# A change to a kernel

A Trainium2 kernel in raw Bass. Each change is traced through the code before it is run; then its result is given, and at the end why.

## The inputs

From the reference program:

~~~python
D_MODEL = 1024
BATCH = 1
SEQ = 512
DEPTH = 1
DEC_BATCH = 8
DEC_SEQ = 8
PAST_LEN = 4096
PAGE_SIZE = 128
N_HEADS = 8
HEAD_DIM = 64
D_ATTN = N_HEADS * HEAD_DIM
D_CONV = 512
CONV_W = 31
N_IDX_HEADS = 8
IDX_DIM = 32
TOPK_MAX = 256
D_FF = 2816
ROPE_THETA = 10000.0
EPS = 1e-6
Q_BLOCK = 128
IDX_W_SCALE = (N_IDX_HEADS * IDX_DIM) ** -0.5
SPLIT_SIZES = [D_CONV, D_CONV, D_ATTN, D_ATTN, D_ATTN, N_IDX_HEADS * IDX_DIM, IDX_DIM, N_IDX_HEADS, D_MODEL, D_MODEL]
P_IN = sum(SPLIT_SIZES)
SPLIT_AT = [int(i) for i in np.cumsum(SPLIT_SIZES)[:-1]]
kernel_name = "macaron_conv_dsa_hybrid_step"
_drawn_inputs = setup_inputs
def setup_inputs(seed: int = 0) -> dict:
    key = jax.random.key(seed)
    ks = jax.random.split(key, 32)
    n_pages = PAST_LEN // PAGE_SIZE
    n_phys = (DEC_BATCH * n_pages * 5) // 4
    def nrm(k, shape, scale):
        return jax.random.normal(k, shape, jnp.float32) * scale
    def gain(k, shape):
        return 1.0 + 0.05 * jax.random.normal(k, shape, jnp.float32)
    perm = jax.random.permutation(ks[6], n_phys)[:DEC_BATCH * n_pages]
    return {
        "x_prompt": nrm(ks[0], (BATCH, SEQ, D_MODEL), 1.0),
        "x_sample": nrm(ks[1], (DEC_BATCH, DEC_SEQ, D_MODEL), 1.0),
        "cache_k": nrm(ks[2], (DEPTH, n_phys, PAGE_SIZE, N_HEADS, HEAD_DIM), 1.0),
        "cache_v": nrm(ks[3], (DEPTH, n_phys, PAGE_SIZE, N_HEADS, HEAD_DIM), 1.0),
        "cache_idx_k": nrm(ks[4], (DEPTH, n_phys, PAGE_SIZE, IDX_DIM), 1.0),
        "state_conv": nrm(ks[5], (DEPTH, DEC_BATCH, CONV_W - 1, D_CONV), 0.5),
        "page_table": perm.reshape(DEC_BATCH, n_pages).astype(jnp.int32),
        "g_ffn1": gain(ks[7], (DEPTH, D_MODEL)),
        "w_ffn1_in": nrm(ks[8], (DEPTH, D_MODEL, 2 * D_FF), D_MODEL ** -0.5),
        "w_ffn1_out": nrm(ks[9], (DEPTH, D_FF, D_MODEL), D_FF ** -0.5),
        "g_mix": gain(ks[10], (DEPTH, D_MODEL)),
        "w_in": nrm(ks[11], (DEPTH, D_MODEL, P_IN), D_MODEL ** -0.5),
        "g_q": gain(ks[12], (DEPTH, HEAD_DIM)),
        "g_k": gain(ks[13], (DEPTH, HEAD_DIM)),
        "w_dw": nrm(ks[14], (DEPTH, CONV_W, D_CONV), CONV_W ** -0.5),
        "b_dw": nrm(ks[15], (DEPTH, D_CONV), 0.02),
        "g_cln": gain(ks[16], (DEPTH, D_CONV)),
        "b_cln": nrm(ks[17], (DEPTH, D_CONV), 0.02),
        "w_cout": nrm(ks[18], (DEPTH, D_CONV, D_MODEL), D_CONV ** -0.5),
        "w_aout": nrm(ks[19], (DEPTH, D_ATTN, D_MODEL), D_ATTN ** -0.5),
        "w_o": nrm(ks[20], (DEPTH, D_MODEL, D_MODEL), D_MODEL ** -0.5),
        "g_ffn2": gain(ks[21], (DEPTH, D_MODEL)),
        "w_ffn2_in": nrm(ks[22], (DEPTH, D_MODEL, 2 * D_FF), D_MODEL ** -0.5),
        "w_ffn2_out": nrm(ks[23], (DEPTH, D_FF, D_MODEL), D_FF ** -0.5),
    }
def setup_inputs(seed=0):
    import zlib
    import numpy as np
    out = dict(_drawn_inputs(seed))
    spreads = {}
    factors = {'g_q': 8.0, 'b_dw': 4.428, 'g_cln': 3.105, 'b_cln': 8.0, 'g_ffn2': 2.868}
    for name, (base, spread) in spreads.items():
        noise = np.random.default_rng([zlib.crc32(name.encode()), seed]).standard_normal(out[name].shape)
        drawn = base * np.exp(spread * noise) if base else spread * noise
        out[name] = __import__('jax').numpy.asarray(drawn.astype(out[name].dtype))
    for name, factor in factors.items():
        out[name] = (out[name] * factor).astype(out[name].dtype)
    return out
~~~

## The kernel

This version passes the check below. Parts that the changes do not touch are left out, as marked.

~~~python
from contextlib import ExitStack
import numpy as np
import concourse.bass as bass
from concourse import mybir
ALU = mybir.AluOpType
ACT = mybir.ActivationFunctionType
AX = mybir.AxisListType
F32 = mybir.dt.float32
F32R = mybir.dt.float32r
BF16 = mybir.dt.bfloat16
I32 = mybir.dt.int32
P = 128
D = 1024
SEQ, NSEQ, NEW = 512, 8, 8
NS = NSEQ * NEW
NT = NS + SEQ
HALF = NT // 2
KD = D // P
FF = 2816
KF = FF // P
H, HD = 8, 64
DA = H * HD
KA = DA // P
IH, ID = 8, 32
CW = 31
DC = 512
KC = DC // P
# ... lines 28 to 32 left out
EPS = 1e-6
# ... lines 34 to 48 left out
def constants():
# ... lines 50 to 56 left out
    for name, d in (("rope", HD), ("ropei", ID)):
        half = d // 2
# ... lines 59 to 61 left out
    half, seq, qry = p % 32 // 16, 2 * (p // 32) + p % 16 // 8, p % 8
# ... lines 63 to 85 left out
def hybrid_step(nc, inp, con, out):
    ctx = ExitStack()
    with ctx:
        base0 = 16512
        used = {}
        def place(off, items):
            res = []
            for name, shape, dt in items:
                size = int(np.prod(shape[1:])) * (2 if dt == BF16 else 4)
                size = (size + 31) // 32 * 32
                assert off + size <= 229344, (name, off, size)
                res.append(nc.alloc_sbuf_tensor_at(name, list(shape), dt, offset=off))
                used[name] = (off, size)
                off += size
            return res, off
        (xT, h_hi, h_lo, w_raw, w_hi, w_lo, rstd, ident, ones, g1c, gmc, g2c, causal, ptile), arena = place(base0, [
            ("xT", (P, KD, NT), F32), ("h_hi", (P, KD, NT), F32R), ("h_lo", (P, KD, NT), F32R),
            ("w_raw", (P, 2, 1024), F32), ("w_hi", (P, 2, 1024), F32R), ("w_lo", (P, 2, 1024), F32R),
            ("rstd", (P, NT), F32), ("ident", (P, P), F32), ("ones", (P, P), F32),
            ("g1c", (P, KD), F32), ("gmc", (P, KD), F32), ("g2c", (P, KD), F32), ("causal", (P, P), F32),
            ("ptile", (P, 2), I32)])
# ... lines 107 to 111 left out
        (a_hi, a_lo, silu_g, prod_t), _ = place(arena, [
            ("a_hi", (P, KF, NT), F32R), ("a_lo", (P, KF, NT), F32R), ("silu_g", (P, 2, NT), F32), ("prod_t", (P, 2, NT), F32)])
        (sq, hf, xnat), _ = place(arena, [("sq", (P, KD, NT), F32), ("hf", (P, 3, NT), F32), ("xnat", (P, TB, D), F32)])
        (vns, vnp, qTp, kTp, qTs, kTs, iT, wisc, S, attT, idxT), m1 = place(arena, [
            ("vns", (NS, DA), F32), ("vnp", (P, 4, DA), F32), ("qTp", (P, KA, SEQ), F32), ("kTp", (P, KA, SEQ), F32),
            ("qTs", (P, KA, NS), F32), ("kTs", (P, KA, NS), F32), ("iT", (P, 3, NT), F32),
            ("wisc", (P, TB, IH), F32), ("S", (P, WIDTH), F32), ("attT", (P, KA, NT), F32), ("idxT", (P, 2, NS), I32)])
        (ring,), _ = place(used["vnp"][0], [("ring", (P, RING, 1024), F32)])
        (a1h, silu1, prod1), e_ = place(used["vnp"][0], [("a1h", (P, 8, SEQ), F32R), ("silu1", (P, 2, SEQ), F32), ("prod1", (P, 2, SEQ), F32)])
        assert e_ <= used["qTs"][0]
        (a1l,), _ = place(m1, [("a1l", (P, 8, SEQ), F32R)])
        (xs, hTs, tmps), e_ = place(used["S"][0], [("xs", (NS, D), F32), ("hTs", (P, KD, NS), F32), ("tmps", (NS, 512), F32)])
        assert e_ <= used["attT"][0]
        (xnp,), _ = place(used["h_hi"][0], [("xnp", (P, 4, D), F32)])
        (sqp,), _ = place(used["h_lo"][0], [("sqp", (P, KD, SEQ), F32)])
        (hfp,), _ = place(used["w_hi"][0], [("hfp", (P, 3, SEQ), F32)])
        (sq1,), e_ = place(used["vnp"][0], [("sq1", (P, KD, SEQ), F32)])
        assert e_ <= used["qTs"][0]
        (idxs, iros, qks, rt1s, rt2s), _ = place(m1, [
            ("idxs", (NS, 1, NI), F32), ("iros", (NS, 1, 12, ID), F32), ("qks", (NS, 2, DA), F32),
            ("rt1s", (NS, 2, H, 32), F32), ("rt2s", (NS, 2, H, 32), F32)])
        (U_p, yacc), _ = place(m1, [("U_p", (P, KC, CW - 1 + SEQ), F32), ("yacc", (P, KC, NT), F32)])
        (rp,), e_ = place(used["yacc"][0], [("rp", (P, 4, SEQ), F32)])
        (idxn,), _ = place(used["yacc"][0], [("idxn", (P, 4, NI), F32)])
# ... lines 136 to 142 stand in the diff
        (ikn,), _ = place(m1, [("ikn", (P, PAGE * ID), F32)])
        (qn,), _ = place(used["kTp"][0], [("qn", (P, 4, DA), F32)])
        (rt1, rt2), _ = place(used["qTp"][0], [("rt1", (P, 4, H, 32), F32), ("rt2", (P, 4, H, 32), F32)])
        (qrep,), _ = place(used["S"][0], [("qrep", (NS, IH, 4, ID), F32)])
        (ikT, qbd, wst, relud), _ = place(m2, [
            ("ikT", (P, 2, 32, P), F32), ("qbd", (P, NSEQ, 2, P), F32), ("wst", (P, NSEQ, 2, 2, 32), F32), ("relud", (P, 4, 512), F32)])
        (a_s, aTs), _ = place(used["qbd"][0], [("a_s", (NS, FF), F32), ("aTs", (P, KF, NS), F32)])
        (hns,), _ = place(used["a_s"][0], [("hns", (NS, D), F32)])
        (EQ, CUM, SEL), _ = place(m2, [("EQ", (P, WIDTH), F32), ("CUM", (P, WIDTH), F32), ("SEL", (P, WIDTH), F32)])
        (permm, unperm, newmask, slotno, iTp, cnts, spread), lookups = place(used["attT"][0], [
            ("permm", (NS, P), F32), ("unperm", (P, NS), F32), ("newmask", (P, NS), F32), ("slotno", (NS, TOPK_S), F32),
            ("iTp", (P, 2, P), F32), ("cnts", (P, 8), F32), ("spread", (P, 2, 2, 2, 32), F32)])
        (RTi,), _ = place(used["S"][0], [("RTi", (P, 16, P), I32)])
        (adig, bdig, ohA, ohB), _ = place(m2, [
            ("adig", (P, 16, P), BF16), ("bdig", (P, 16, P), BF16), ("ohA", (P, 2, NPAGE, 16, 8), BF16), ("ohB", (P, 2, NPAGE, 16, 8), BF16)])
        (tmpi,), _ = place(used["ohA"][0], [("tmpi", (P, 16, P), I32)])
        (X, lblo, pgp), _ = place(used["ohB"][0] + used["ohB"][1], [("X", (P, NSEQ, P), F32), ("lblo", (P, 8, P), F32), ("pgp", (P, 64, 16), F32)])
        (bd,), _ = place(m2, [("bd", (P, P, 16), F32)])
        (dptb,), _ = place(used["ohA"][0] + used["tmpi"][1], [("dptb", (P, P, 16), F32)])
        (ptb, ptf, dpt, cend, prl, pgs), e_ = place(lookups, [
            ("ptb", (P, NSEQ * NPAGE), I32), ("ptf", (P, NSEQ * NPAGE), F32), ("dpt", (P, NSEQ * NPAGE), F32),
            ("cend", (P, 16), F32), ("prl", (P, 2, P), F32), ("pgs", (P, 2, NS), F32)])
        assert e_ <= used["attT"][0] + used["attT"][1]
        (kv, G, qb, kprod, sgb, U_s, nlog), _ = place(m2, [
            ("kv", (P, KV, 2, DA), F32), ("G", (P, 16, NS), F32), ("qb", (P, 4, DA), F32), ("kprod", (P, 2, DA), F32),
            ("sgb", (P, 2, NT), F32), ("U_s", (P, KC, NSEQ, CW - 1 + NEW), F32), ("nlog", (NS, H, NS), F32)])
        (L, zq), e_ = place(used["qb"][0], [("L", (NS, H, TOPK_S + NS), F32), ("zq", (P, 4, 2, 56), F32)])
        assert e_ <= used["sgb"][0]
        (pT, pnT, mz), e_ = place(used["L"][0], [("pT", (P, 2, H, NS), F32), ("pnT", (NS, H, NS), F32), ("mz", (P, 2, DA), F32)])
        assert e_ <= used["zq"][0]
        (conv_mean, ysq), _ = place(used["sgb"][0], [("conv_mean", (P, NT), F32), ("ysq", (P, KC, NT), F32)])
        (stn, unat), e_ = place(used["attT"][0], [("stn", (120, 2, DC), F32), ("unat", (P, 2, DC), F32)])
        assert e_ <= used["attT"][0] + used["attT"][1]
        (bias_new, m8, headmask, qsel), e_ = place(used["S"][0], [
            ("bias_new", (P, 3, SEQ), F32), ("m8", (P, 8), F32), ("headmask", (P, DA), F32), ("qsel", (P, 16), F32)])
        assert e_ <= used["attT"][0]
        (ropetp, ropeip, iro), e_ = place(used["attT"][0], [
            ("ropetp", (P, TB, HD), F32), ("ropeip", (P, TB, ID), F32), ("iro", (P, 4, 12, ID), F32)])
        assert e_ <= used["attT"][0] + used["attT"][1]
        (pTp, gpack), e_ = place(used["iT"][0], [("pTp", (P, 2, 4, P), F32), ("gpack", (P, KC, NS), F32)])
        assert e_ <= used["wisc"][0]
        (Lp, Pp, mzb), e_ = place(used["h_lo"][0], [("Lp", (P, 2, SEQ), F32), ("Pp", (P, 4, SEQ), F32), ("mzb", (P, 2, DA), F32)])
# ... lines 185 to 191 stand in the diff
        wi_dram = nc.dram_tensor("wi_scratch", (NS, IH), F32, kind="Internal").ap()
        gate_dram = nc.dram_tensor("gate_scratch", (8, P, 2 * NT), F32, kind="Internal").ap()
        sems = {}
        def S_(name):
            if name not in sems:
                sems[name] = ctx.enter_context(nc.semaphore(name))
            return sems[name]
# ... lines 199 to 204 left out
        UM = UA
        UO = UM + 8
        U2 = UO + 8
        C_FFN = 11 + 6
        ROOT = {"sample 1": 1, "prompt 1": 2, "sample 2": 3, "qk sample": 4, "prompt 2": 5, "q": 6, "k": 7, "conv": 8, "all 3": 9}
# ... lines 210 to 235 left out
        def pair_ps(half, m):
            return ps[:, 4 * half + 2 * m:4 * half + 2 * m + 2, 0:HALF]
        def halves(ap):
            return ap.rearrange("p (h n) -> p h n", h=2)
        win_v = inp["w_in"].rearrange("o (k p) n -> p (o k) n", p=P)
        @block.sync
        def _(sp):
            n_ring = [0]
            def stream(src):
                i = n_ring[0]
                n = src.shape[1] * src.shape[2]
                if i >= RING:
                    sp.wait_ge(S_("ring_used"), i - RING + 1)
                sp.dma_start(ring[:, i % RING, 0:n].rearrange("p (k n) -> p k n", k=src.shape[1]), src).then_inc(S_(f"ring{i % RING}"), 16)
                n_ring[0] += 1
            def load(u, src, slot, n):
                sp.wait_ge(S_("lo_ready"), u + 1)
                sp.sem_inc(S_("turns"), 1)
                dst = w_raw[:, slot, 0:n]
                sp.dma_start(dst.rearrange("p (k n) -> p k n", k=src.shape[1]), src).then_inc(S_(f"raw{slot}"), 16)
# ... lines 256 to 283 left out
            def query_load(n):
                if n >= 4:
                    sp.wait_ge(S_("kv_used"), n - 3)
                sp.dma_start(qb[:, n % 4, :], q_dram[n:n + 1, :].to_broadcast([P, DA])).then_inc(S_(f"qb{n % 4}"), 16)
            sent = [0]
            def queries(u):
                while sent[0] < NS and (u >= in_unit(9) + 4 if sent[0] < 4 else KEYS[sent[0] - 4] + 3 <= u):
                    if sent[0] == 0:
                        sp.wait_ge(S_("nat_stored"), 1)
                        sp.wait_ge(S_("idxT_ready"), 1)
# ... lines 294 to 307 left out
            def native_load(m, src, n):
                if m >= 6:
                    sp.wait_ge(S_("ring_used"), N_RING + m - 5)
                elif m in (1, 4):
                    sp.wait_ge(S_("lo_ready"), UA + (2 if m == 1 else 1))
                else:
                    sp.wait_ge(S_("unit_used"), UA + (1 if m in (0, 5) else 2))
                sp.dma_start(wn[:, SLOT[m % 6], 0:n].rearrange("p (k n) -> p k n", k=src.shape[1]), src).then_inc(S_(f"ring{(N_RING + m) % RING}"), 16)
# ... lines 316 to 319 left out
            for m in range(NB, NATIVE):
# ... lines 321 to 326 left out
                if n == 10:
                    sp.wait_ge(S_("qk_ready"), 3)
                    for b in range(4):
                        for key, src in (("k_", kn[:, b, :]), ("v_", vnp[:, b, :]), ("ik_", iro[:, b, 8, :])):
                            sp.dma_start(out[key + "prompt"][P * b:P * (b + 1)], src).then_inc(S_("kv_out"), 16)
                if n == 13:
                    sp.wait_ge(S_("kv_out"), 16 * 12)
                    for b in range(2):
                        sp.dma_start(stn[:, b, :], inp["state_conv"][0, 4 * b:4 * b + 4].rearrange("s t c -> (s t) c")).then_inc(S_("state_in"), 16)
# ... lines 336 to 349 stand in the diff
                    load(UO + 2 * i + j, vo[:, 4 * j:4 * j + 4, bass.ds(i * 256, 256)], j, 1024)
            ffn(U2, inp["w_ffn2_in"], inp["w_ffn2_out"])
            for tb in range(TB):
                sp.wait_ge(S_("y_ready"), 2 * (tb + 1))
                dst = out["y_sample"] if tb == 0 else out["y_prompt"][P * (tb - 1):P * tb]
                sp.dma_start(dst, xnat[0:NS if tb == 0 else P, tb, :]).then_inc(S_("y_out"), 16)
            sp.wait_ge(S_("y_out"), 16 * TB)
        @block.tensor
        def _(pe):
# ... lines 359 to 363 left out
            def unit(u, slot, x_hi, x_lo, kc0, nk, half, first, last, between=None):
                pe.wait_ge(S_("lo_ready"), u + 3)
                hi = w_hi[:, slot, 0:nk * 256].rearrange("p (k n) -> p k n", k=nk)
                lo = w_lo[:, slot, 0:nk * 256].rearrange("p (k n) -> p k n", k=nk)
                for m in range(2):
                    if m and between:
                        between()
                    for k in range(nk):
                        for w, x, fst in ((hi, x_hi, True), (hi, x_lo, False), (lo, x_hi, False)):
                            for hf_ in range(2):
                                mm = pe.matmul(ps[:, 4 * half + 2 * m + hf_, 0:HALF], w[:, k, m * P:(m + 1) * P],
                                               x[:, kc0 + k, hf_ * HALF:(hf_ + 1) * HALF],
                                               start=(first and k == 0 and fst), stop=(last and k == nk - 1 and w is lo))
                mm.then_inc(S_("unit_used"), 1)
            def norm_sums(n):
# ... lines 379 to 383 left out
                mm.then_inc(S_("sums_ready"), 1)
            def prompt_sums(n, bank, squares):
# ... lines 386 to 388 left out
                mm.then_inc(S_("sums_ready"), 1)
# ... lines 390 to 399 left out
            def prompt_unit(u, x_hi, x_lo, c0, kc0, nk, half, first, last):
# ... lines 401 to 408 left out
                mm.then_inc(S_("unit_used"), 1)
# ... lines 410 to 668 left out
            def mix_unit(n):
# ... lines 670 to 678 left out
                half = 1 if n in (2, 3, 6, 7) else 0
# ... lines 680 to 688 left out
            def values(b):
                g, r, a0 = b // 8, b % 8 // 2, 2 * (b % 2)
                if b % 8 < 2 and g >= 2:
                    pe.wait_ge(S_("mz_ready"), g - 1)
# ... lines 693 to 700 left out
                        if c == 1:
                            mm.then_inc(S_("pv_used"), 1)
            def group_out(g):
# ... lines 704 to 710 stand in the diff
                pe.wait_ge(S_("logits_ready"), NS + 1)
                pe.wait_ge(S_("u_ready"), 4)
                for h in range(H):
# ... lines 714 to 716 left out
            def probs_turn():
                pe.wait_ge(S_("shift_ready"), 2)
                for c in range(2):
                    for h in range(H):
                        pe.transpose(ps[:, 5 + c, h * NS:(h + 1) * NS], L[:, h, c * P:(c + 1) * P], ident[0:NS, 0:NS])
                for h in range(H):
# ... lines 723 to 732 stand in the diff
                for f in range(8):
                    if f >= 2:
                        pe.wait_ge(S_("qkT_evac"), f + 1)
                    for j in range(KA):
# ... lines 737 to 761 left out
            pe.wait_ge(S_("us_state"), 1 + 2 * KC)
            pe.wait_ge(S_("unat_evac"), 2)
            steps = [(b, h) for b in range(4) for h in range(H)]
            def plogits(i):
                b, h = steps[i]
                r = 64 * (h % 2)
                if i >= 2:
                    pe.wait_ge(S_("plog_used"), i - 1)
                pe.matmul(ps[:, i % 2, 0:P * (b + 1)], qTp[r:r + 64, h // 2, P * b:P * (b + 1)], kTp[r:r + 64, h // 2, 0:P * (b + 1)],
                          start=True, stop=True).then_inc(S_("plog_done"), 1)
            def pturn(i):
# ... lines 773 to 778 left out
                mm.then_inc(S_("pturn_done"), 1)
            def pvalue(i):
# ... lines 781 to 783 left out
                if i >= 4:
                    pe.wait_ge(S_("patt_evac"), i // 2 - 1)
                for kb in range(b + 1):
# ... lines 787 to 792 stand in the diff
                if 2 <= i <= len(steps) + 1:
                    pturn(i - 2)
                if i >= 3:
# ... lines 796 to 826 stand in the diff
            for tb in range(TB):
                n = NS if tb == 0 else P
                c0 = 0 if tb == 0 else NS + P * (tb - 1)
# ... lines 830 to 837 left out
        def _(act):
            own = [0]
            def link(ins):
                own[0] += 1
                ins.then_inc(S_("act_own"), 1)
            def settle():
                act.wait_ge(S_("act_own"), own[0])
            def split_hi(u, slot, n=1024, k=None):
                act.wait_ge(S_(f"raw{slot}"), 16 * (k + 1))
                act.wait_ge(S_("unit_used"), u + 1)
                act.activation(w_hi[:, slot, 0:n], w_raw[:, slot, 0:n], ACT.Copy).then_inc(S_("hi_ready"), 1)
# ... lines 849 to 851 left out
            def root(n):
                act.wait_ge(S_("ms_ready"), ROOT["all 3"])
                act.activation(rstd[:, :], rstd[:, :], ACT.Sqrt).then_inc(S_("root_ready"), 1)
                for k in range(KD):
                    act.wait_ge(S_("hf_ready"), KD * n + k + 1)
                    act.activation(h_hi[:, k, :], hf[:, k % 3, :], ACT.Copy).then_inc(S_("hhi_ready"), 1)
            def ffn(u0, ping0, f):
                with act.Fori(0, FF // 256) as i:
                    h0 = u0 // 2
                    split_hi(4 * i + (u0 + 1), 1, k=2 * i + h0)
                    split_hi(4 * i + (u0 + 2), 0, k=2 * i + (h0 + 1))
                    act.wait_ge(S_("unit_used"), 4 * i + (u0 + 4))
                    act.wait_ge(S_("prod_taken"), 2 * i + (22 * f + 1))
                    for m in range(2):
                        ins = act.activation(halves(silu_g[:, m, :]), pair_ps(0, m), ACT.Silu)
                        ins.then_inc(S_("silu_ready" if m == 0 else "ping_free"), 1)
                    split_hi(4 * i + (u0 + 3), 1, k=2 * i + (h0 + 1))
                    split_hi(4 * i + (u0 + 4), 0, k=2 * i + (h0 + 2))
                for i in range(2):
                    h0 = u0 // 2 + 22
# ... lines 872 to 880 left out
            def sample_norm(n):
                act.activation(hns[:, :], xs[:, :], ACT.Square, accum_out=small[0:NS, 48:49]).then_inc(S_("ssq_ready"), 1)
                act.wait_ge(S_("ms_ready"), ROOT[f"sample {n + 1}"])
# ... lines 884 to 888 left out
            def evac_a(t):
                c = 4 if t < 5 else 2
                act.wait_ge(S_("aT_done"), t + 1)
                act.activation(aTs[:, 4 * t:4 * t + c, :], ps[:, 4 + t % 2, 0:c * NS].rearrange("p (c n) -> p c n", c=c), ACT.Copy).then_inc(S_("aT_evac"), 1)
# ... lines 893 to 897 left out
            def prompt_norm(n, h_f):
                act.wait_ge(S_("ms_ready"), ROOT[f"prompt {n + 1}"])
# ... lines 900 to 1024 left out
            for i in range(8):
# ... lines 1026 to 1037 left out
                if i == 2:
                    act.wait_ge(S_("logitsT_done"), 2)
                    act.activation(pT[:, :, :, :], ps[:, 5:7, :].rearrange("p c (h q) -> p c h q", h=H), ACT.Copy).then_inc(S_("probsT_evac"), 1)
                    act.activation(pnT[:, :, :], ps[0:NS, 7, :].rearrange("p (h q) -> p h q", h=H), ACT.Copy).then_inc(S_("probsT_evac"), 1)
# ... lines 1042 to 1058 left out
            for b in range(2):
                act.wait_ge(S_("st_done"), b + 1)
                for j in range(KC):
                    act.activation(U_s[:, j, 4 * b:4 * b + 4, 0:CW - 1], ps[:, b, j * 120:(j + 1) * 120].rearrange("p (s t) -> p s t", s=4),
                                   ACT.Copy).then_inc(S_("us_state"), 1)
            act.wait_ge(S_("unat_done"), 1)
            act.activation(unat[:, 0, :], ps[:, 2, :], ACT.Copy).then_inc(S_("unat_evac"), 1)
            act.activation(unat[0:NS, 1, :], ps[0:NS, 3, :], ACT.Copy).then_inc(S_("unat_evac"), 1)
# ... lines 1067 to 1069 left out
            def pexp(i):
                b = i // H
                nk = P * (b + 1)
                act.wait_ge(S_("plog_used"), i + 1)
                if i >= 4:
                    act.wait_ge(S_("pturn_done"), i - 3)
                act.activation(Pp[:, i % 4, 0:nk], Lp[:, i % 2, 0:nk], ACT.Exp, scale=-1.0, bias=small[:, 52 + i % 4:53 + i % 4],
                               accum_out=small[:, 56 + i % 4:57 + i % 4]).then_inc(S_("pexp_ready"), 1)
            def pscale(i):
                nk = P * (i // H + 1)
                act.wait_ge(S_("psum_ready"), i + 1)
                act.activation(Pp[:, i % 4, 0:nk], Pp[:, i % 4, 0:nk], ACT.Copy, scale=small[:, 60 + i % 4:61 + i % 4]).then_inc(S_("pprob_ready"), 1)
            def pevac(i):
                b = i // H
                act.wait_ge(S_("pturn_done"), i + 1)
# ... lines 1085 to 1088 left out
            def pout(i):
                b, hp = i // 8, (i % 8) // 2
                act.wait_ge(S_("patt_done"), i + 1)
                act.activation(attT[:, hp, NS + P * b:NS + P * (b + 1)], ps[:, 6 + i // 2 % 2, 0:P], ACT.Copy).then_inc(S_("patt_evac"), 1)
# ... lines 1093 to 1100 left out
                if i >= 3 and (i - 3) % 2 == 1:
                    pout(i - 3)
                if i % 3 != 2 and 12 + 2 * (i // 3) + i % 3 < 32:
                    fill(12 + 2 * (i // 3) + i % 3)
# ... lines 1105 to 1119 stand in the diff
            root(2)
            ffn(U2, C_FFN, 1)
        @block.vector
        def _(dve):
            own = [0]
            def link(ins):
                own[0] += 1
                ins.then_inc(S_("dve_own"), 1)
                return ins
            def settle():
                dve.wait_ge(S_("dve_own"), own[0])
            def lk(ins):
                link(ins)
                settle()
# ... lines 1134 to 1137 left out
            def norm(n, gain):
                dve.wait_ge(S_("sums_ready"), 5)
                dve.tensor_scalar(halves(rstd[:, :]), ps[:, 0:2, 0:HALF], 1.0 / D, EPS, ALU.mult, ALU.add).then_inc(S_("ms_ready"), 1)
                dve.wait_ge(S_("root_ready"), ROOT["all 3"])
                lk(dve.reciprocal(rstd[:, :], rstd[:, :]))
                def low(k):
                    dve.wait_ge(S_("hhi_ready"), KD + 1 + k + 1)
                    dve.tensor_tensor(h_lo[:, k, :], hf[:, k % 3, :], h_hi[:, k, :].bitcast(F32), ALU.subtract).then_inc(S_("h_ready"), 1)
# ... lines 1146 to 1154 left out
            def ffn(u0, f):
                with dve.Fori(0, FF // 256) as i:
                    for j in range(1, 5):
                        split_lo(4 * i + (u0 + j), j % 2)
                    dve.wait_ge(S_("unit_used"), 4 * i + (u0 + 6))
                    dve.wait_ge(S_("ping_free"), i + (C_FFN + 1))
                    for m in range(2):
                        dve.tensor_tensor(halves(prod_t[:, m, :]), halves(silu_g[:, m, :]), pair_ps(1, m), ALU.mult).then_inc(S_("prod_taken"), 1)
                    dve.wait_ge(S_("prod_taken"), 2 * i + (22 * f + 3))
                    dve.sem_inc(S_("pong_free"), 1)
                    for m in range(2):
                        dve.tensor_copy(a_hi[:, bass.ds(2 * i + m, 1), :].rearrange("p o n -> p (o n)"), prod_t[:, m, :]).then_inc(S_("ahi_ready"), 1)
# ... lines 1167 to 1172 left out
                for i in range(2):
                    for half in range(2):
# ... lines 1175 to 1177 left out
                        dve.wait_ge(S_("unit_used"), 12 * i + (u0 + 44 + 6 * half + 5 + 3))
                        for m in range(2):
                            xm = halves(xT[:, 4 * i + 2 * half + m, :])
                            ins = dve.scalar_tensor_tensor(out=xm, in0=pair_ps(half, m), scalar=0.5, in1=xm, op0=ALU.mult, op1=ALU.add)
                            ins.then_inc(S_("x_updated" if m == 0 else ("ping_free" if half == 0 else "pong_free")), 1)
            dve.sem_inc(S_("lo_ready"), 2)
            dve.sem_inc(S_("unit_used"), 2)
            dve.sem_inc(S_("merge_free"), 2)
# ... lines 1186 to 1188 left out
            dve.memset(ones[:, :], 1.0).then_inc(S_("ones_ready"), 1)
            def sample_norm(n, gain, bank):
                dve.wait_ge(S_("ssq_ready"), n + 1)
                dve.tensor_scalar(small[0:NS, 49:50], small[0:NS, 48:49], 1.0 / D, EPS, ALU.mult, ALU.add).then_inc(S_("ms_ready"), 1)
# ... lines 1193 to 1215 left out
                dve.tensor_scalar(rstd[:, NS:NT], ps[:, bank, :], 1.0 / D, EPS, ALU.mult, ALU.add).then_inc(S_("ms_ready"), 1)
# ... lines 1217 to 1239 left out
            for hf_ in range(2):
# ... lines 1241 to 1243 left out
                ins = dve.scalar_tensor_tensor(out=xh, in0=tmps[:, :], scalar=0.5, in1=xh, op0=ALU.mult, op1=ALU.add)
# ... lines 1245 to 1343 left out
            def out_add(t, cg):
                dve.wait_ge(S_("unit_used"), out_unit(t, cg) + 4)
                for m in range(2):
                    xm = xT[:, 2 * cg + m, NS:NT]
                    ins = dve.scalar_tensor_tensor(out=xm, in0=ps[:, 2 * (cg % 2) + m, :], scalar=0.5, in1=xm, op0=ALU.mult, op1=ALU.add)
# ... lines 1349 to 1457 left out
            def onehot(s):
                if s >= 2:
                    dve.wait_ge(S_("onehot_used"), s - 1)
                for d in range(16):
# ... lines 1462 to 1466 left out
                    ins = dve.tensor_scalar(ob_, b_in, float(d), pcol[:, 0:1], ALU.is_equal, ALU.mult)
# ... lines 1468 to 1501 left out
            for c in range(2):
                ins = dve.scalar_tensor_tensor(out=idxT[:, c, :].rearrange("p (s q) -> p s q", s=NSEQ), in0=pgs[:, c, :].rearrange("p (s q) -> p s q", s=NSEQ),
# ... lines 1504 to 1538 left out
            dve.tensor_scalar(rstd[:, NS:NT], ps[:, 0, :], 1.0 / D, EPS, ALU.mult, ALU.add).then_inc(S_("ms_ready"), 1)
# ... lines 1540 to 1583 left out
            def prompt_qk(w):
# ... lines 1585 to 1589 left out
                dve.wait_ge(S_("root_ready"), ROOT["qk"[w]])
# ... lines 1591 to 1609 left out
            dve.tensor_tensor(L[:, :, :], L[:, :, :], mx.unsqueeze(2).to_broadcast([NS, H, TOPK_S + NS]), ALU.subtract).then_inc(S_("shift_ready"), 1)
# ... lines 1611 to 1617 left out
            def prompt_mask(b, n, t):
# ... lines 1619 to 1622 left out
                dve.tensor_tensor_reduce(Lp[:, n % 2, 0:nk], ps[:, n % 2, 0:nk], bias, -HD ** -0.5, -TAKEN,
                                         ALU.add, ALU.min, small[:, 52 + t:53 + t]).then_inc(S_("plog_used"), 1)
# ... lines 1625 to 1627 left out
            def own_heads(g):
# ... lines 1629 to 1631 left out
                dve.tensor_tensor((mz if g < 2 else mzb)[:, g % 2, :], ps[:, 4 + g % 2, :], headmask[:, :], ALU.mult).then_inc(S_("mz_ready"), 1)
            ys = yacc[:, :, 0:NS].rearrange("p k (s t) -> p k s t", s=NSEQ)
            def conv_tap(j):
                if j:
                    settle()
                for k in range(KC):
# ... lines 1638 to 1644 left out
                    else:
                        link(dve.scalar_tensor_tensor(out=yacc[:, k, NS:NT], in0=U_p[:, k, j:j + SEQ], scalar=wj, in1=yacc[:, k, NS:NT], op0=ALU.mult, op1=ALU.add))
                        dve.scalar_tensor_tensor(out=ys[:, k], in0=U_s[:, k, :, j:j + NEW], scalar=wj, in1=ys[:, k], op0=ALU.mult, op1=ALU.add)\
                            .then_inc(S_("ln_in"), 1)
            own_heads(0)
            choose(3)
            settle()
            dve.wait_ge(S_("us_state"), 2 * KC + 1)
            dve.wait_ge(S_("kv_out"), 16 * 12)
            dve.wait_ge(S_("qkT_evac"), 10)
            for i in range(33):
                if i < 32:
                    prompt_mask(i // H, i, i % 4)
                if i < CW:
                    conv_tap(i)
                if i:
                    prompt_quotient(i - 1, (i - 1) % 4)
# ... lines 1662 to 1714 stand in the diff
                    split_lo(UO + 2 * pr + j, j % 2)
# ... lines 1716 to 1722 stand in the diff
            for f in range(2 * TB):
                n = NS if f < 2 else P
                dve.wait_ge(S_("y_done"), f + 1)
                dve.tensor_copy(xnat[0:n, f // 2, 512 * (f % 2):512 * (f % 2) + 512], ps[0:n, f % 2, :]).then_inc(S_("y_ready"), 1)
        @block.gpsimd
        def _(pool):
            def split_lo(u, slot, n):
                pool.wait_ge(S_("hi_ready"), u + 1)
                pool.tensor_tensor(w_lo[:, slot, 0:n], w_raw[:, slot, 0:n], w_hi[:, slot, 0:n].bitcast(F32), ALU.subtract)\
# ... lines 1732 to 1742 left out
            for dst, name in ((gqb, "g_q"), (gkb, "g_k")):
                pool.dma_start(dst[:, :], inp[name].to_broadcast([P, HD])).then_inc(S_("gain_in"), 16)
# ... lines 1745 to 1754 left out
            pool.indirect_dma_start(ikn[:, :], None, ik_rows, bass.IndirectOffsetOnAxis(ap=ptile[:, 0:1], axis=0)).then_inc(S_("ik_in"), 16)
            pool.wait_ge(S_("ikT_evac"), 8)
            pool.indirect_dma_start(ikn[:, :], None, ik_rows, bass.IndirectOffsetOnAxis(ap=ptile[:, 1:2], axis=0)).then_inc(S_("ik_in"), 16)
# ... lines 1758 to 1800 left out
            pool.dma_start(qsel[:, :], con["qsel"]).then_inc(S_("hm_in"), 16)
            while sent[0] < NS + KV:
                gather()
            pool.wait_ge(S_("logits_ready"), NS + 1)
            pool.memset(zq[:, :, :, :], 0.0).then_inc(S_("zq_zero"), 1)
# ... lines 1806 to 1824 stand in the diff
_IN = ["x_prompt", "x_sample", "cache_k", "cache_v", "cache_idx_k", "state_conv", "page_table", "g_ffn1", "w_ffn1_in",
       "w_ffn1_out", "g_mix", "w_in", "g_q", "g_k", "w_dw", "b_dw", "g_cln", "b_cln", "w_cout", "w_aout", "w_o",
       "g_ffn2", "w_ffn2_in", "w_ffn2_out"]
_OUT = [("y_prompt", (SEQ, D), (1, SEQ, D)), ("y_sample", (NS, D), (NSEQ, NEW, D)),
        ("k_prompt", (SEQ, DA), (1, 1, SEQ, H, HD)), ("v_prompt", (SEQ, DA), (1, 1, SEQ, H, HD)),
        ("ik_prompt", (SEQ, ID), (1, 1, SEQ, ID)), ("conv_prompt", (CW - 1, DC), (1, 1, CW - 1, DC)),
        ("k_sample", (NS, DA), (1, NSEQ, NEW, H, HD)), ("v_sample", (NS, DA), (1, NSEQ, NEW, H, HD)),
        ("ik_sample", (NS, ID), (1, NSEQ, NEW, ID)), ("conv_sample", (1, NSEQ, CW - 1, DC), (1, NSEQ, CW - 1, DC))]
# ... lines 1833 to 1846 left out
    for name, shape, _ in _OUT:
# ... lines 1848 to 1851 left out
~~~

## The check

Each version is built for the chip and then run in the instruction-level simulator with its race detector on. The run must end, and the outputs must be finite and agree with the reference within bounds. A version can fail by a data race, a semaphore race, a deadlock, NaN or inf, wrong values, a read of memory that it has not written, or a refusal by the build. The simulator fills memory that was never written with NaN and refuses most reads of bytes that still belong to an earlier tile.

## Change 1, to the kernel above

~~~diff
--- before.py
+++ after.py
@@ -136,7 +136,7 @@
         m2 = m1 + 4 * 2 * NT * 4
         assert e_ <= m2
         (kn,), _ = place(used["yacc"][0], [("kn", (P, 4, DA), F32)])
-        (gate_c,), _ = place(used["h_hi"][0], [("gate_c", (P, 4, 2, NT), F32)])
+        (gate_a,), _ = place(used["h_hi"][0], [("gate_a", (P, 4, 2, NT), F32)])
         (wn,), _ = place(used["w_raw"][0], [("wn", (P, 6, 1024), F32)])
         (h32,), _ = place(used["h_lo"][0], [("h32", (P, KD, NT), F32)])
         (c_hi, c_lo), _ = place(used["h_lo"][0], [("c_hi", (P, KC, NT), F32R), ("c_lo", (P, KC, NT), F32R)])
@@ -185,7 +185,8 @@
         assert e_ <= used["w_raw"][0]
         (t_hi, t_lo), _ = place(used["vns"][0], [("t_hi", (P, KA, NT), F32R), ("t_lo", (P, KA, NT), F32R)])
         (m_hi, m_lo), _ = place(m2, [("m_hi", (P, KD, NT), F32R), ("m_lo", (P, KD, NT), F32R)])
-        (mc, gate_a), _ = place(used["kTp"][0], [("mc", (P, 2, NT), F32), ("gate_a", (P, 4, 2, NT), F32)])
+        (gate_c,), e_ = place(used["kTp"][0], [("gate_c", (P, 4, 2, NT), F32)])
+        assert e_ <= used["attT"][0]
         (ropet, ropei), _ = place(lookups, [("ropet", (P, TB, HD), F32), ("ropei", (P, TB, ID), F32)])
         ps = ctx.enter_context(nc.psum_tensor("ps", [P, 8, 512], F32))
         q_dram = nc.dram_tensor("q_scratch", (NS, DA), F32, kind="Internal").ap()
@@ -336,14 +337,15 @@
             vc = inp["w_cout"].rearrange("o (k p) n -> p (o k) n", p=P)
             va = inp["w_aout"].rearrange("o (k p) n -> p (o k) n", p=P)
             sp.wait_ge(S_("ring_used"), N_RING + 35)
-            load(UM, vc[:, :, 0:256], 0, 1024)
+            load(UM, va[:, :, 0:256], 0, 1024)
             sp.wait_ge(S_("ring_used"), N_RING + 38)
-            load(UM + 1, va[:, :, 0:256], 1, 1024)
+            load(UM + 1, va[:, :, 256:512], 1, 1024)
             sp.wait_ge(S_("gate_saved"), 16 * 9)
-            sp.dma_start(gate_c[:, :, :, :].rearrange("p i m n -> p i (m n)"), gate_dram.rearrange("(g i) p n -> g p i n", g=2)[0]).then_inc(S_("gate_c_in"), 16)
-            with sp.Fori(0, 3) as i:
-                load(2 * i + (UM + 2), vc[:, :, bass.ds(i * 256 + 256, 256)], 0, 1024)
-                load(2 * i + (UM + 3), va[:, :, bass.ds(i * 256 + 256, 256)], 1, 1024)
+            sp.dma_start(gate_a[:, :, :, :].rearrange("p i m n -> p i (m n)"), gate_dram.rearrange("(g i) p n -> g p i n", g=2)[1]).then_inc(S_("gate_a_in"), 16)
+            load(UM + 2, va[:, :, 512:768], 0, 1024)
+            load(UM + 3, va[:, :, 768:1024], 1, 1024)
+            for i in range(4):
+                load(UM + 4 + i, vc[:, :, 256 * i:256 * i + 256], i % 2, 1024)
             vo = inp["w_o"].rearrange("o (k p) n -> p (o k) n", p=P)
             with sp.Fori(0, 4) as i:
                 for j in range(2):
@@ -704,7 +706,7 @@
                 pe.wait_ge(S_("mz_ready"), g + 1)
                 own = mz if g < 2 else mzb
                 for hp in range(KA):
-                    mm = pe.matmul(ps[:, 0, hp * NS + 16 * g:hp * NS + 16 * g + 16], own[:, g % 2, hp * P:(hp + 1) * P], qsel[:, :],
+                    mm = pe.matmul(ps[:, 4, hp * NS + 16 * g:hp * NS + 16 * g + 16], own[:, g % 2, hp * P:(hp + 1) * P], qsel[:, :],
                                    start=True, stop=True, skip_group_check=True)
                 mm.then_inc(S_("att_group"), 1)
             def logits_turn():
@@ -723,10 +725,10 @@
                     mm = pe.transpose(ps[0:NS, 7, h * NS:(h + 1) * NS], L[:, h, TOPK_S:TOPK_S + NS], ident[0:NS, 0:NS])
                 mm.then_inc(S_("logitsT_done"), 1)
             def new_values():
-                pe.wait_ge(S_("plog_used"), 32)
+                pe.wait_ge(S_("mz_ready"), 3)
                 for h in range(H):
                     r = 64 * (h % 2)
-                    pe.matmul(ps[r:r + 64, 0, 256 + (h // 2) * NS:256 + (h // 2 + 1) * NS], vns[:, h * HD:(h + 1) * HD], pnT[:, h, :],
+                    pe.matmul(ps[r:r + 64, 4, 256 + (h // 2) * NS:256 + (h // 2 + 1) * NS], vns[:, h * HD:(h + 1) * HD], pnT[:, h, :],
                               start=True, stop=True, skip_group_check=True)
             def qk_turn():
                 pe.wait_ge(S_("qk_ready"), 3)
@@ -787,6 +789,12 @@
                     mm = pe.matmul(ps[r:r + 64, 6 + i // 2 % 2, 0:P], vnp[:, kb, h * HD:(h + 1) * HD], pTp[:, i % 2, kb, :],
                                    start=(kb == 0), stop=(kb == b))
                 mm.then_inc(S_("patt_done"), 1)
+            def conv_sums(st, x):
+                for k in range(KC):
+                    pe.wait_ge(S_("ln_in"), KC * st + k + 1)
+                    for hf_ in range(2):
+                        mm = pe.matmul(ps[:, hf_, 0:HALF], ones[:, :], x[:, k, hf_ * HALF:(hf_ + 1) * HALF], start=(k == 0), stop=(k == KC - 1))
+                mm.then_inc(S_("sums_ready"), 1)
             for i in range(len(steps) + 3):
                 if i < len(steps):
                     plogits(i)
@@ -796,31 +804,33 @@
                     pvalue(i - 3)
                 if i % 3 != 2 and i < 33:
                     values(10 + 2 * (i // 3) + i % 3)
-            pe.wait_ge(S_("patt_evac"), 16)
-            new_values()
-            for g in range(4):
-                group_out(g)
-            for st in range(2):
-                for k in range(KC):
-                    pe.wait_ge(S_("ln_in"), KC * st + k + 1)
-                    for hf_ in range(2):
-                        mm = pe.matmul(ps[:, (1, 6)[st] + hf_, 0:HALF], ones[:, :], (ysq if st else yacc)[:, k, hf_ * HALF:(hf_ + 1) * HALF],
-                                       start=(k == 0), stop=(k == KC - 1))
-                mm.then_inc(S_("sums_ready"), 1)
-            pe.wait_ge(S_("atts_evac"), 1)
-            pe.wait_ge(S_("c_ready"), KC)
-            pe.wait_ge(S_("t_ready"), KA)
-            with pe.Fori(0, 4) as i:
-                pe.wait_ge(S_("merge_free"), 2 * i + 1)
-                unit(2 * i + UM, 0, c_hi, c_lo, 0, 4, 0, True, True)
-                pe.wait_ge(S_("merge_free"), 2 * i + 2)
-                unit(2 * i + (UM + 1), 1, t_hi, t_lo, 0, 4, 1, True, True)
-            pe.wait_ge(S_("m_ready"), KD + 1)
+                if i == 32:
+                    new_values()
+                    for g in range(3):
+                        group_out(g)
+                if i == 33:
+                    pe.wait_ge(S_("plog_used"), 32)
+                    conv_sums(0, yacc)
+            group_out(3)
+            conv_sums(1, ysq)
+            for v in range(KD):
+                if v == 0:
+                    pe.wait_ge(S_("t_ready"), KA)
+                    pe.wait_ge(S_("patt_evac"), 16)
+                if v == 1:
+                    pe.wait_ge(S_("ms_ready"), ROOT["conv"])
+                if v == 4:
+                    pe.wait_ge(S_("c_ready"), KC)
+                pe.wait_ge(S_("merge_free"), v + 1)
+                unit(UM + v, v % 2, t_hi if v < 4 else c_hi, t_lo if v < 4 else c_lo, 0, 4, 1 - v % 2, True, True)
+            pe.wait_ge(S_("merge_free"), KD + 1)
+            pe.wait_ge(S_("m_ready"), 5)
             with pe.Fori(0, 2) as i:
                 for half in range(2):
                     pe.wait_ge(S_("o_free"), 2 * i + (half + 1))
-                    unit(4 * i + (UO + 2 * half), 0, m_hi, m_lo, 0, 4, half, True, False)
-                    unit(4 * i + (UO + 2 * half + 1), 1, m_hi, m_lo, 4, 4, half, False, True)
+                    unit(4 * i + (UO + 2 * half), 0, m_hi, m_lo, 0, 4, 1 - half, True, False)
+                    pe.wait_ge(S_("m_ready"), KD + 1)
+                    unit(4 * i + (UO + 2 * half + 1), 1, m_hi, m_lo, 4, 4, 1 - half, False, True)
             norm_sums(2)
             ffn(1, U2, C_FFN - 1, C_FFN - 1, KD)
             pe.wait_ge(S_("pong_free"), C_FFN + 13)
@@ -1105,15 +1115,31 @@
             for k in range(KC):
                 act.wait_ge(S_("xc_ready"), k + 1)
                 act.activation(ysq[:, k, :], yacc[:, k, :], ACT.Square).then_inc(S_("ln_in"), 1)
+            act.wait_ge(S_("atts_evac"), 1)
+            act.wait_ge(S_("patt_evac"), 16)
+            for k in range(KA):
+                act.activation(t_hi[:, k, :], attT[:, k, :], ACT.Copy).then_inc(S_("thi_ready"), 1)
+            def merge_hi(u):
+                split_hi(u, u % 2, k=u // 2)
             act.wait_ge(S_("ms_ready"), ROOT["conv"])
             act.activation(rstd[:, :], rstd[:, :], ACT.Sqrt).then_inc(S_("root_ready"), 1)
+            merge_hi(UM + 2)
+            act.wait_ge(S_("pturn_done"), 32)
+            act.wait_ge(S_("att_group"), 4)
             for k in range(KC):
                 act.wait_ge(S_("xc_ready"), KC + k + 1)
                 act.activation(yacc[:, k, :], yacc[:, k, :], ACT.Silu, bias=bcln[:, k:k + 1]).then_inc(S_("swish_ready"), 1)
-            h0 = UM // 2
+                act.wait_ge(S_("swish_ready"), k + 1)
+                act.activation(c_hi[:, k, :], yacc[:, k, :], ACT.Copy).then_inc(S_("chi_ready"), 1)
+            merge_hi(UM + 3)
+            merge_hi(UM + 4)
+            merge_hi(UM + 5)
+            for v in range(4):
+                merge_hi(UM + 6 + v)
+                for m in range(2):
+                    act.wait_ge(S_("merge_step"), 2 * v + m + 1)
+                    act.activation(m_hi[:, 2 * v + m, :], gate_c[:, v, m, :], ACT.Copy).then_inc(S_("mhi_ready"), 1)
             for j in range(2, 9):
-                split_hi(UM + j, j % 2, k=h0 + j // 2)
-            for j in range(1, 9):
                 split_hi(UO + j, j % 2, k=(UO + j) // 2)
             act.wait_ge(S_("o_free"), 2 + 4)
             squares(2)
@@ -1662,53 +1688,56 @@
                 if i in (9, 21):
                     own_heads(1 if i == 9 else 2)
             own_heads(3)
-            dve.wait_ge(S_("att_group"), 4)
-            lk(dve.tensor_copy(attT[:, :, 0:NS], ps[:, 0, 0:KA * NS].rearrange("p (k q) -> p k q", k=KA)))
-            dve.tensor_tensor(attT[:, :, 0:NS], attT[:, :, 0:NS], ps[:, 0, KA * NS:2 * KA * NS].rearrange("p (k q) -> p k q", k=KA), ALU.add)\
-                .then_inc(S_("atts_evac"), 1)
             dve.wait_ge(S_("gate_saved"), 16 * 9)
             dve.wait_ge(S_("sums_ready"), 3)
             mu = conv_mean[:, :]
-            lk(dve.tensor_scalar(halves(mu), ps[:, 1:3, 0:HALF], 1.0 / DC, None, ALU.mult))
+            lk(dve.tensor_scalar(halves(mu), ps[:, 0:2, 0:HALF], 1.0 / DC, None, ALU.mult))
             for k in range(KC):
                 dve.tensor_tensor(yacc[:, k, :], yacc[:, k, :], mu, ALU.subtract).then_inc(S_("xc_ready"), 1)
+            dve.wait_ge(S_("att_group"), 4)
+            lk(dve.tensor_copy(attT[:, :, 0:NS], ps[:, 4, 0:KA * NS].rearrange("p (k q) -> p k q", k=KA)))
+            dve.tensor_tensor(attT[:, :, 0:NS], attT[:, :, 0:NS], ps[:, 4, KA * NS:2 * KA * NS].rearrange("p (k q) -> p k q", k=KA), ALU.add)\
+                .then_inc(S_("atts_evac"), 1)
+            for k in range(KA):
+                dve.wait_ge(S_("thi_ready"), k + 1)
+                dve.tensor_tensor(t_lo[:, k, :], attT[:, k, :], t_hi[:, k, :].bitcast(F32), ALU.subtract).then_inc(S_("t_ready"), 1)
             dve.wait_ge(S_("sums_ready"), 4)
-            dve.tensor_scalar(halves(rstd[:, :]), ps[:, 6:8, 0:HALF], 1.0 / DC, EPS, ALU.mult, ALU.add).then_inc(S_("ms_ready"), 1)
+            dve.tensor_scalar(halves(rstd[:, :]), ps[:, 0:2, 0:HALF], 1.0 / DC, EPS, ALU.mult, ALU.add).then_inc(S_("ms_ready"), 1)
             dve.wait_ge(S_("ms_ready"), ROOT["conv"])
             dve.wait_ge(S_("root_ready"), ROOT["conv"])
             lk(dve.reciprocal(rstd[:, :], rstd[:, :]))
+            dve.wait_ge(S_("xc_ready"), KC)
             for k in range(KC):
                 dve.scalar_tensor_tensor(out=yacc[:, k, :], in0=yacc[:, k, :], scalar=gcln[:, k:k + 1], in1=rstd[:, :], op0=ALU.mult, op1=ALU.mult)\
                     .then_inc(S_("xc_ready"), 1)
-            dve.wait_ge(S_("patt_evac"), 16)
-            for k in range(KA):
-                lk(dve.tensor_copy(t_hi[:, k, :], attT[:, k, :]))
-                dve.tensor_tensor(t_lo[:, k, :], attT[:, k, :], t_hi[:, k, :].bitcast(F32), ALU.subtract).then_inc(S_("t_ready"), 1)
-            dve.wait_ge(S_("gate_c_in"), 16)
-            dve.wait_ge(S_("gate_in"), 16)
-            with dve.Fori(0, 4) as i:
-                dve.wait_ge(S_("unit_used"), 2 * i + (UM + 3))
+            def gate(v):
+                g = gate_a[:, v, :, :] if v < 4 else gate_c[:, v - 4, :, :]
+                if v % 4 == 0:
+                    dve.wait_ge(S_("gate_c_in" if v else "gate_a_in"), 16)
+                dve.wait_ge(S_("unit_used"), UM + v + 3)
                 for m in range(2):
-                    dve.tensor_tensor(halves(mc[:, m, :]), halves(gate_c[:, bass.ds(i, 1), m, :].rearrange("p o n -> p (o n)")), pair_ps(0, m), ALU.mult)\
-                        .then_inc(S_("mc_part" if m == 0 else "merge_free"), 1)
-                dve.wait_ge(S_("unit_used"), 2 * i + (UM + 4))
-                ga = [gate_a[:, bass.ds(i, 1), m, :].rearrange("p o n -> p (o n)") for m in range(2)]
-                for m in range(2):
-                    dve.tensor_tensor(halves(ga[m]), halves(ga[m]), pair_ps(1, m), ALU.mult)\
-                        .then_inc(S_("mc_part" if m == 0 else "merge_free"), 1)
-                dve.wait_ge(S_("merge_free"), 2 * i + 4)
-                dve.wait_ge(S_("mc_part"), 2 * i + 2)
-                for m in range(2):
-                    dve.tensor_tensor(mc[:, m, :], mc[:, m, :], ga[m], ALU.add).then_inc(S_("merge_step"), 1)
-                dve.wait_ge(S_("merge_step"), 4 * i + 2)
-                mh = [m_hi[:, bass.ds(2 * i + m, 1), :].rearrange("p o n -> p (o n)") for m in range(2)]
-                ml = [m_lo[:, bass.ds(2 * i + m, 1), :].rearrange("p o n -> p (o n)") for m in range(2)]
-                for m in range(2):
-                    dve.tensor_copy(mh[m], mc[:, m, :]).then_inc(S_("merge_step"), 1)
-                dve.wait_ge(S_("merge_step"), 4 * i + 4)
-                for m in range(2):
-                    dve.tensor_tensor(ml[m], mc[:, m, :], mh[m].bitcast(F32), ALU.subtract).then_inc(S_("m_ready"), 1)
-                dve.wait_ge(S_("m_ready"), 2 * i + 3)
+                    ins = dve.tensor_tensor(halves(g[:, m, :]), halves(g[:, m, :]), pair_ps(1 - v % 2, m), ALU.mult)
+                    if m == 0:
+                        link(ins)
+                    else:
+                        ins.then_inc(S_("merge_free"), 1)
+                if v >= 4:
+                    dve.wait_ge(S_("merge_free"), v + 3)
+                    settle()
+                    for m in range(2):
+                        dve.tensor_tensor(g[:, m, :], g[:, m, :], gate_a[:, v - 4, m, :], ALU.add).then_inc(S_("merge_step"), 1)
+                    for m in range(2):
+                        dve.wait_ge(S_("mhi_ready"), 2 * (v - 4) + m + 1)
+                        dve.tensor_tensor(m_lo[:, 2 * (v - 4) + m, :], g[:, m, :], m_hi[:, 2 * (v - 4) + m, :].bitcast(F32), ALU.subtract)\
+                            .then_inc(S_("m_ready"), 1)
+            gate(0)
+            for k in range(KC):
+                dve.wait_ge(S_("chi_ready"), k + 1)
+                dve.tensor_tensor(c_lo[:, k, :], yacc[:, k, :], c_hi[:, k, :].bitcast(F32), ALU.subtract).then_inc(S_("c_ready"), 1)
+                if k == 1:
+                    gate(1)
+            for v in range(2, KD):
+                gate(v)
             dve.wait_ge(S_("lo_ready"), UO + 3)
             for pr in range(4):
                 for j in (1, 2):
@@ -1716,7 +1745,7 @@
                 dve.wait_ge(S_("unit_used"), UO + 2 * pr + 4)
                 for m in range(2):
                     xm = halves(xT[:, 2 * pr + m, :])
-                    ins = dve.tensor_tensor(xm, xm, pair_ps(pr % 2, m), ALU.add)
+                    ins = dve.tensor_tensor(xm, xm, pair_ps(1 - pr % 2, m), ALU.add)
                     ins.then_inc(S_("x_updated" if m == 0 else "o_free"), 1)
             norm(2, g2c)
             ffn(U2, 1)
@@ -1806,19 +1835,12 @@
             while sent[0] < 2 * NS:
                 gather()
             gates = gate_dram.rearrange("(g i) p n -> g p i n", g=2)
-            pool.wait_ge(S_("pturn_done"), 32)
-            pool.wait_ge(S_("att_group"), 4)
-            for k in range(KC):
-                pool.wait_ge(S_("swish_ready"), k + 1)
-                pool.tensor_copy(c_hi[:, k, :], yacc[:, k, :]).then_inc(S_("chi_ready"), 1)
-                pool.wait_ge(S_("chi_ready"), k + 1)
-                pool.tensor_tensor(c_lo[:, k, :], yacc[:, k, :], c_hi[:, k, :].bitcast(F32), ALU.subtract).then_inc(S_("c_ready"), 1)
             pool.wait_ge(S_("lo_ready"), UM + 2)
             pool.wait_ge(S_("ring_used"), N_RING + NATIVE)
             for u in range(UM, UO + 1):
-                if u == UM + 1:
-                    pool.wait_ge(S_("t_ready"), KA)
-                    pool.dma_start(gate_a[:, :, :, :].rearrange("p i m n -> p i (m n)"), gates[1]).then_inc(S_("gate_in"), 16)
+                if u == UM + 2:
+                    pool.wait_ge(S_("att_group"), 4)
+                    pool.dma_start(gate_c[:, :, :, :].rearrange("p i m n -> p i (m n)"), gates[0]).then_inc(S_("gate_c_in"), 16)
                 split_lo(u, u % 2, 1024)
             pool.wait_ge(S_("state_kept"), 16)
             pool.wait_ge(S_("unat_out"), 32)
~~~

### Trace

1. Diff order:
 - `gate_a` moves to `h_hi`, `gate_c` to `kTp`; `mc` goes.
 - SP loads four `w_aout` tiles, then four `w_cout` tiles, for units UM..UM+7; `gate_a` arrives on `gate_a_in`.
 - `group_out` and `new_values` move from bank 0 to bank 4 and wait on `mz_ready` 3.
 - `conv_sums` uses banks 0 and 1 for both sums; the calls move into the step loop.
 - PE runs eight unrolled merge units, half `1 - v % 2`, then output units with half `1 - half`.
 - ACT takes `t_hi`, `c_hi`, `m_hi` and `merge_hi`.
 - DVE reorders its tail and gains `gate(v)`.
 - Pool loses the `c_hi`/`c_lo` work and loads `gate_c` at UM+2.

2. Space. `gate_a` is 4·2·576·4 = 18432 bytes, exactly `h_hi`. `gate_c` starts at `kTp`: 8192 + 1024 + 1024 + 6912 + 160 = 17312 takes it to `S`, so it covers 1120 bytes of `bias_new` and all of `pTp` and `gpack`. `t_hi`/`t_lo` take 18432 bytes = `vns` 2048 + `vnp` 8192 + `qTp` 8192, ending exactly at `kTp`. No overlap between t and gate_c.

3. Could the `gate_c` DMA land over live bytes? Pool waits `att_group` 4, raised by `group_out(3)` after PE's whole step loop. PE matmuls complete in program order, as the Trainium skill's TensorE page states, so the reads of `kTp` and `pTp` are over. `bias_new` is read by `prompt_mask`, all before `own_heads(3)`, whose `mz_ready` 4 gates `group_out(3)`. The `gpack` users are in omitted lines; the old `gate_a` covered it as well, and PE already waits `unat_evac` 2 before the step loop.

4. Is `gate_dram` group 0 stored before Pool reads it? `att_group` 4 does not imply DVE's `gate_saved` wait, which follows `own_heads(3)`. The stores, and the pacing of `sgb`, lie in omitted lines. `sgb` holds one pair of rows, so a later gate needs the earlier store done, and group 0 is the first four of eight slots; Pool also waits `ring_used` `N_RING + NATIVE`. The printed lines show no failure, but this edge remains the least visible.

5. Bank 4. `values` fills `4 + g % 2`; g = 3 uses bank 5. The last `values` call is 10 + 20 + 1 = 31, at i = 31. At i = 32 `new_values` waits `mz_ready` 3, so `own_heads(2)` has finished reading bank 4. `new_values` takes columns 256..511, `group_out` 0..255, each a single `start=True` matmul, so cleared written-bits harm nothing. `pnT`, evacuated by ACT long before `unat_evac`, is ordered by PE's wait on the latter.

6. Banks 0 and 1. At i = 33 PE waits `plog_used` 32, so the last logits read is done, then `ln_in` 1..4 from the last tap at DVE's i = 30. `conv_sums(1, ysq)` rewrites these banks: could DVE still be reading the mean? `ln_in` 5 needs ACT's square, which needs `xc_ready` 1, after `lk(... mu ...)` settled. Closed. Unit v = 0 writes banks 4 to 7 after `t_ready` KA (bank 4 read) and `patt_evac` 16 (banks 6, 7). Unit v = 1 writes 0 to 3 after `ms_ready` 8, which follows the variance read.

7. Attention split. ACT waits `atts_evac` 1 and `patt_evac` 16, so `attT` is whole, and PE has finished with `vns`, `vnp`, `qTp`. DVE waits `thi_ready` k + 1 for `t_lo`. No cycle: DVE's `att_group` 4 needs PE past `conv_sums(0)`, needing of DVE only earlier work, such as its last tap and `own_heads(3)`.

8. Conv branch. DVE's in-place scaling of `yacc` follows `sums_ready` 4, so the squares have been read. ACT keeps the `pturn_done` 32 and `att_group` 4 waits before `c_hi` overwrites `Lp`, `Pp`, and by chaining `c_lo` over `mzb` is covered. The Copy waits `swish_ready` k + 1; DVE's `c_lo` waits `chi_ready`. PE waits `c_ready` KC before v = 4.

9. Merge counts; `merge_free` starts at 2. v = 0 and 1 need 1 and 2; v = 2 needs 3 (`gate(0)`, same half); v = 7 needs 8 (`gate(5)`). `gate` waits `unit_used` UM + v + 3, as UM + 3 did for unit UM. In `gate(4)`, `merge_free` v + 3 = 7 = 2 + 5 gates, and `settle` covers the linked m = 0 product, so both factors are visible. `merge_step` 1, 2 release ACT's `m_hi`; DVE waits `mhi_ready` 1, 2. For v = 7 the steps are 7 and 8.

10. Could ACT's order deadlock? `merge_hi(UM+2)` needs unit UM, which needs only `t_ready` and Pool's first split. `merge_hi(UM+3)` needs unit v = 1. `merge_hi(UM+5)` needs unit v = 3, hence `gate(1)`, placed after c_lo k = 1; the Silus precede it on ACT. `merge_hi(UM+9)` needs unit v = 7, hence `gate(5)`, whose `m_hi` copies come at index 1, earlier. Pool is not blocked: at UM+2 only `att_group` 4. SP's UM+2 load needs `lo_ready` UM+3, Pool's split of UM. Covered `split_hi` units are UM+2..UM+9, then UO+2..UO+8: none missing or doubled.

11. Slots and weights. `u % 2` and `u // 2` match the raw slots for even UM, which Pool's kept `split_lo(u, u % 2, 1024)` already relies on. Units v < 4 pair `t_*` with `va`, the rest `c_*` with `vc`; gate groups 1 and 0 agree.

12. Output units. `merge_free` 9 = 2 + gates 0..6, so half 1 is free after `gate(6)`. `m_ready` starts at 1 (the old loop waited 2i + 3 after its pair): 5 covers kc 0..3, 9 covers all and follows `gate(7)`, freeing half 0 before UO+2. DVE reads `1 - pr % 2`, matching. `norm_sums(2)` reuses low banks after ACT's `o_free` 6, so the swapped last half is evacuated.

13. Operands. ACT and DVE may read PSUM; each new DVE op has one PSUM input at most, and ACT's Copy to F32R already serves `w_hi`. ACT's reads of `gate_c` precede `mhi_ready` 8, seen by DVE before `hf` reuses the arena.

14. Weighing: the riskiest new access is Pool's `gate_c` load; its SBUF side is closed by `pool.wait_ge(S_("att_group"), 4)`, and its DRAM side rests on omitted pacing, a possible race only. No certain fault was found. The forecast is a pass.

Verdict before the run: it passes the check (chance of passing: 79 in 100).

### Result

The version passed the check. It also gave the right result on a Trainium2 chip.

## Why change 1 passed

A near version failed with a data race:

~~~text
PsumBankConflict: PSUM bank conflict (core 0): DVE READ(ps) and the earlier PE WRITE(ps) both use PSUM bank 0, partitions 0-31, and nothing orders them: the earlier instruction is PE instruction #3716 and engine DVE is only synchronized with PE instructions through #3711.
Prior Instruction I-5524 :  PE Matmult out=[dt.float32@ps_set:[[4096, 128], [1, 288]]] in=[dt.float32r@m_hi_193_set:[[4608, 128], [1, 288]], dt.float32r@w_lo_54_set:[[2048, 128], [1, 128]]] start_tensor_calc=False stop_tensor_calc=False tile_size=(128, 128) tile_position=(0, 0) 
[cut]
~~~

From that version to this one:

~~~diff
--- before.py
+++ after.py
@@ -829,7 +829,7 @@
                 for half in range(2):
                     pe.wait_ge(S_("o_free"), 2 * i + (half + 1))
-                    unit(4 * i + (UO + 2 * half), 0, m_hi, m_lo, 0, 4, half, True, False)
+                    unit(4 * i + (UO + 2 * half), 0, m_hi, m_lo, 0, 4, 1 - half, True, False)
                     pe.wait_ge(S_("m_ready"), KD + 1)
-                    unit(4 * i + (UO + 2 * half + 1), 1, m_hi, m_lo, 4, 4, half, False, True)
+                    unit(4 * i + (UO + 2 * half + 1), 1, m_hi, m_lo, 4, 4, 1 - half, False, True)
             norm_sums(2)
             ffn(1, U2, C_FFN - 1, C_FFN - 1, KD)
@@ -1746,5 +1746,5 @@
                 for m in range(2):
                     xm = halves(xT[:, 2 * pr + m, :])
-                    ins = dve.tensor_tensor(xm, xm, pair_ps(pr % 2, m), ALU.add)
+                    ins = dve.tensor_tensor(xm, xm, pair_ps(1 - pr % 2, m), ALU.add)
                     ins.then_inc(S_("x_updated" if m == 0 else "o_free"), 1)
             norm(2, g2c)
~~~

The place where this most easily breaks is the hand-over from the last gates to the output units. Unit v = 7 fills half `1 - v % 2` = 0, banks 0 to 3, and `gate(7)` reads them last.

PE starts the output loop after `merge_free` `KD + 1` = 9, which is 2 plus gates 0 to 6, and after `m_ready` 5. Only half 1 is proved free then. The line that holds is `unit(4 * i + (UO + 2 * half), 0, m_hi, m_lo, 0, 4, 1 - half, True, False)`: unit UO goes to half 1. Half 0 is written first by UO+2, after `pe.wait_ge(S_("m_ready"), KD + 1)`, which `gate(7)` completes. DVE's `pair_ps(1 - pr % 2, m)` matches.

The near version used `half`, so UO wrote banks 0 to 3 at once. Its message shows a matmul of `m_hi` by `w_lo` into bank 0 and an unordered DVE read, likely `gate(7)`'s. #3716 is five after #3711; the first `w_lo` matmul of UO's bank 0 is its fifth, which fits. `o_free` starts at 2, so its first two waits order nothing. The unchanged kernel also used `half`, protected by one `m_ready` `KD + 1` wait before the loop.

The rule comes from the message; the PSUM page agrees.

The trace in hindsight. The forecast was right, and step 12 decided it: its counts for `merge_free` 9, `m_ready` 5 and 9 are exact, although step 14 ranked the `gate_c` load as riskier.

Step 1, "the calls move into the step loop": false for one of the two; only `conv_sums(0, yacc)` moves there, and `conv_sums(1, ysq)` runs after the loop. In the same step, only `new_values` takes the `mz_ready` 3 wait; `group_out` keeps its wait on `g + 1`.

Step 8, "ACT keeps the `pturn_done` 32 and `att_group` 4 waits": false; the diff takes them from Pool and adds them on ACT.

Step 10, "needs only t_ready and Pool's first split": false; before unit UM, PE also completes `conv_sums(1, ysq)` and waits `patt_evac` 16. No cycle follows, since ACT's squares come earlier.

Step 4 left the DRAM order of `gate_dram` group 0 open on left-out lines; the pass settles it for the simulator only. The 160 bytes of `wisc` in step 2, the banks of `values` in step 5 and the tap's `ln_in` counts in step 6 also rest on left-out lines.

To carry over. When a wait before a loop that writes PSUM is weakened so that the loop starts earlier, count which bank half each remaining wait proves free. Check that the loop's first unit writes that half and that the readers use the same mapping.
